# A change to a kernel

A Trainium2 kernel in raw Bass. Each change is traced through the code before it is run; then its result is given, and at the end why.

## The inputs

From the reference program:

~~~python
D_MODEL = 1024
BATCH = 1
SEQ = 256
DEPTH = 2
N_A_LAYERS = DEPTH // 2
N_B_LAYERS = DEPTH - N_A_LAYERS
EPS = 1e-6
PLE_DIM = 256
D_FF = ((8 * D_MODEL // 3 + 255) // 256) * 256
A_KEY_DIM = 128
A_HEADS = D_MODEL // A_KEY_DIM
A_VAL_DIM = D_MODEL // A_HEADS
A_WIDTH = A_HEADS * A_KEY_DIM
A_CHUNK = 64
B_HEADS = 16
B_NOPE = 128
B_ROPE = 64
B_VDIM = 128
B_Q_LORA = 512
B_KV_LORA = 256
Q_BLOCK = 128
ROPE_THETA = 10000.0
HEAD_DIM = 64
MOBA_HEADS = D_MODEL // (2 * HEAD_DIM)
NSA_HEADS = D_MODEL // (2 * HEAD_DIM)
NSA_KV_GROUPS = 2
NSA_HPG = NSA_HEADS // NSA_KV_GROUPS
MOBA_BLOCK = 256
MOBA_TOPK = 3
CMP_LEN = 32
CMP_STRIDE = 16
SLC_BLOCK = 64
SLC_TOPN = 16
WINDOW = 512
Q_CHUNK = 128
RMS_EPS = 1e-6
NEG = -1e9
FORCE_BONUS = 1e4
MOBA_W = MOBA_HEADS * HEAD_DIM
NSA_W = NSA_HEADS * HEAD_DIM
KV_W = NSA_KV_GROUPS * HEAD_DIM
SPLITS = [MOBA_W] * 4 + [NSA_W] + [KV_W] * 6 + [3 * NSA_HEADS] + [NSA_W]
D_IN = sum(SPLITS)
_drawn_inputs = setup_inputs
def setup_inputs(seed=0):
    out = dict(first_inputs(seed))
    for name, value in second_inputs(seed + 1).items():
        if name != "x":
            out[name + "_2"] = value
    return out
def setup_inputs(seed=0):
    import zlib
    import numpy as np
    out = dict(_drawn_inputs(seed))
    spreads = {}
    factors = {'a_out_gain': 4.461,
     'kv_norm_in': 8.0,
     'kv_latent_norm': 8.0,
     'b_q_norm': 8.0,
     'b_ada_2': 2.849,
     'pe_k_2': 8.0}
    for name, (base, spread) in spreads.items():
        noise = np.random.default_rng([zlib.crc32(name.encode()), seed]).standard_normal(out[name].shape)
        drawn = base * np.exp(spread * noise) if base else spread * noise
        out[name] = __import__('jax').numpy.asarray(drawn.astype(out[name].dtype))
    for name, factor in factors.items():
        out[name] = (out[name] * factor).astype(out[name].dtype)
    return out
~~~

## The kernel

This version passes the check below. Parts that the changes do not touch are left out, as marked.

~~~python
import numpy as np
import concourse.bass as bass
from concourse import mybir
F32 = mybir.dt.float32
F32R = mybir.dt.float32r
BF16 = mybir.dt.bfloat16
I32 = mybir.dt.int32
U32 = mybir.dt.uint32
ACT = mybir.ActivationFunctionType
ALU = mybir.AluOpType
AX = mybir.AxisListType
P = 128
T = 256
TB = T // P
D = 1024
KD = D // P
# ... lines 17 to 25 left out
AHEAD = NSLOT - 1
# ... lines 27 to 31 left out
HEADS_B = 16
NOPE, ROPE, VDIM = 128, 64, 128
SCALE_B = float((NOPE + ROPE) ** -0.5)
HEADS_C = 8
# ... lines 36 to 75 left out
        self.at, self.count, self.last = at, {}, None
# ... lines 77 to 79 left out
        self.last = (sem, n)
# ... lines 81 to 85 left out
        self.last = (sem, self.count[sem.name])
def chunk_table():
    first, n = {}, 0
    sizes = []
    for f, after in ((0, [("hgrn", 16), ("aout", 4)]), (1, [("ple0", 5), ("kvd", 2)]),
                     (2, [("dq", 2), ("kvup", 4), ("uq", 8), ("bout", 8)]), (3, [("ple1", 5)])):
# ... lines 92 to 95 left out
        first[name] = n
# ... lines 97 to 99 left out
def build(nc, io, known):
    at = {}
    first, n_chunks = chunk_table()
    used = {first["kvd"] + 1: (HC, 0)}
    parts = {first["kvd"] + 1: (2, 0)}
# ... lines 105 to 116 left out
    sem = {n: nc.alloc_semaphore(n) for n in names}
    landed = [[sem[f"landed{r}{h}"] for h in range(2)] for r in range(NRAW)]
    hi_ready, lo_ready, pe_groups = sem["hi_ready"], sem["lo_ready"], sem["pe_groups"]
    act_steps, dve_steps, pool_steps = sem["act_steps"], sem["dve_steps"], sem["pool_steps"]
    gate_scaled, up_scaled, silu_ready = sem["gate_scaled"], sem["up_scaled"], sem["silu_ready"]
    hidden_ready, hidden_hi, hidden_lo = sem["hidden_ready"], sem["hidden_hi"], sem["hidden_lo"]
    def when(name):
        s, n = known[name] if known else ("pe_groups", 1)
        return sem[s], n
    base = [(nc.sbuf_base + 63) // 64 * 64]
    def fixed(name, shape, dt=F32):
        size = int(np.prod(shape[1:])) * 4
        t = nc.alloc_sbuf_tensor_at(name, shape, dt, offset=base[0])
        base[0] += (size + 63) // 64 * 64
        return t
    w_raw = fixed("w_raw", [P, NRAW, CH])
    w_at = base[0]
    w_hi = fixed("w_hi", [P, NSLOT, CH], F32R)
    w_lo = fixed("w_lo", [P, NSLOT, CH], F32R)
    X = fixed("X", [P, KD, T])
    sq_at = base[0]
    sq = fixed("sq", [P, KD, T])
    rs = fixed("rs", [P, T])
    std = fixed("std", [P, T])
    ones = fixed("ones", [P, P])
    const = fixed("const", [P, C_N])
    ident_bf = fixed("ident_bf", [P, P], BF16)
    caus_bf = fixed("caus_bf", [P, P], BF16)
    cos = fixed("cos", [P, T])
    sin = fixed("sin", [P, T])
    col0 = fixed("col0", [P, 104])
# ... lines 148 to 155 stand in the diff
    oml = fixed("oml", [P, KD])
    small = fixed("small", [P, 64])
    rst = fixed("rst", [P, TB])
    csf = fixed("csf", [P, KD])
    mods = fixed("mods", [P, 2, 24])
    gpre = fixed("gpre", [P, KD])
# ... lines 162 to 169 stand in the diff
        def place(name, shape, dt=F32):
            size = int(np.prod(shape[1:])) * 4
            t = nc.alloc_sbuf_tensor_at(name, shape, dt, offset=pos[0])
            pos[0] += (size + 63) // 64 * 64
            assert pos[0] <= nc.sbuf_usable_end, (name, pos[0])
            return t
        return place, pos
    place, _ = at_offset(region)
    xtok = place("xtok", [P, TB, D])
    vrow0 = place("vrow0", [P, P])
    place, _ = at_offset(latent_at)
# ... lines 181 to 187 left out
    place, _ = at_offset(region)
# ... lines 189 to 196 left out
    place, _ = at_offset(region)
# ... lines 198 to 202 left out
    hg_g = place("hg_g", [P, KD, T])
    hg_f0 = place("hg_f0", [P, KD, T])
    hg_f = [hg_f0, sq]
    hg_s = place("hg_s", [P, KD, 2, P])
# ... lines 207 to 215 stand in the diff
    ptl = place("ptl", [P, 2, T], F32R)
    place, _ = at_offset(region)
    pp = place("pp", [P, KD, T])
    pg = place("pg", [P, KD, T])
# ... lines 220 to 222 left out
    place, _ = at_offset(sq_at + 2 * T * 4)
# ... lines 224 to 227 left out
    place, posn = at_offset(region)
    oh_at = posn[0]
    qn = place("qn", [P, HEADS_B, T])
    ol_at = posn[0]
    kn = place("kn", [P, HEADS_B, T])
    qr = place("qr", [P, HEADS_B // 2, T])
# ... lines 234 to 241 stand in the diff
    rs2 = place("rs2", [P, T])
    std2 = place("std2", [P, T])
    place, _ = at_offset(oh_at)
    oh = place("oh", [P, HEADS_B, T], F32R)
    place, _ = at_offset(ol_at)
    ol = place("ol", [P, HEADS_B, T], F32R)
    place, _ = at_offset(temp_at)
# ... lines 249 to 252 left out
    place, _ = at_offset(sq_at)
    ptB = place("ptB", [P, 2, 2, 3 * P])
    place, posn = at_offset(region)
# ... lines 256 to 281 left out
    place, _ = at_offset(temp_at)
# ... lines 283 to 291 left out
    place, _ = at_offset(latent_at)
    kc2 = place("kc2", [P, 2, GROUPS, T])
    place, _ = at_offset(y_at)
    y2 = place("y2", [P, KD, T])
    place, _ = at_offset(sq_at)
    bias = place("bias", [P, HEADS_C, T], BF16)
    place, _ = at_offset(sq_at + HEADS_C * T * 2)
    gates_f = place("gates_f", [24, T])
    twin = [nc.alloc_psum_tensor(f"twin{i}", [P, 2, 512], F32) for i in range(4)]
    bank = [twin[i // 2][:, i % 2, :] for i in range(8)]
    ident = const[:, C_IDENT:C_IDENT + P]
    def g_norm(l, g):
        return lambda k: col0[:, (l * 4 + g) * KD + k:(l * 4 + g) * KD + k + 1]
    def g_kv(k):
        return col0[:, 81 + k:82 + k]
    def g_latent(k):
        return col0[:, 89 + k:90 + k]
    def g_q(k):
        return col0[:, 91 + k:92 + k]
    def g_final(k):
        return col0[:, 95 + k:96 + k]
    out_gain = col0[:, 80:81]
    def sums_bank(s):
        if s in (4, 8):
            return {4: 6, 8: 2}[s]
        return 4 if s in (0, 2, 6, 10, 12) else 3
    def rep(ap, n):
        shape = list(ap.shape)
        return ap.unsqueeze(1).to_broadcast([shape[0], n] + shape[1:])
    def two(ap):
        return ap.rearrange("p (a n) -> p a n", a=2)
    def f32(ap):
        return ap.bitcast(F32)
    def half_columns(c, h):
        return slice(HC * h, HC * h + (used[c][h] or 8)) if c in used else slice(HC * h, HC * (h + 1))
# ... lines 327 to 329 left out
    WIN = ([("qm", j) for j in range(2)] + [("km", j) for j in range(2)] + [("vm", j) for j in range(2)]
           + [("zm", j) for j in range(2)] + [("qn", j) for j in range(2)]
           + [("kcvc", 0), ("kskw", 0)] + [("zn", j) for j in range(2)] + [("gl", 0), ("vsvw", 0)])
    ITEMS = [("cmp", 0, False, False)] + [("moba", m, True, True) for m in range(4)]
# ... lines 334 to 338 left out
    def _(sp):
        def half_free(c, h, i2=0):
            if c >= NRAW:
                sp.wait_ge(lo_ready, 2 * (c - NRAW) + h + 1 + i2)
# ... lines 343 to 444 left out
    def _(pool):
        did = Steps(at)
# ... lines 447 to 450 left out
        def modulation(f):
            l = f // 2
            pool.wait_ge(*when({0: ("x", 0, 3), 1: ("x", 2, 3), 2: ("x", 4, 3), 3: ("x", 6, 3)}[f]))
            for k in range(KD):
                for part in range(MOD_PARTS):
                    n = MOD_PARTS * (KD * f + k) + part
                    if n >= 2:
                        pool.wait_ge(sem["mod_steps"], n - 1)
                    col = 256 * MOD * (f % 2) + MOD_COLS * part
                    pool.dma_start(mod_raw[:, n % 2, :], io["w_ada_2"][l][P * k:P * (k + 1), col:col + MOD_COLS]).then_inc(sem[f"mod_landed{n % 2}"], 16)
                if f == 1 and k == 1:
                    turns_of_angles()
                if f == 1 and k == 2:
                    reduce_angles()
                if f == 1 and k == 3:
                    quarter_turn()
# ... lines 467 to 554 left out
    def _(act):
        did = Steps(at)
        A = nc.scalar.activation
# ... lines 558 to 568 left out
        def hi(c, it=None, halves=(0, 1)):
            if c >= n_chunks:
                return
            i2 = 0 if it is None else 32 * it
            i4 = 0 if it is None else 4 * it
            for h in halves:
                act.wait_ge(landed[c % NRAW][h], 16 * landings[c][h] + i2)
                if c >= NSLOT and h == 0:
                    act.wait_ge(pe_groups, when(("chunk", c - NSLOT))[1] + i4)
                cols = half_columns(c, h)
                A(w_hi[:, c % NSLOT, cols], w_raw[:, c % NRAW, cols], ACT.Copy).then_inc(*did(hi_ready))
        def high(nu, v, gain, m, xh=xh):
# ... lines 581 to 732 left out
        def ple(l, nu, v, s):
# ... lines 734 to 741 left out
            if l == 1:
                act.wait_ge(*when("gain_c"))
                A(small[:, GAIN_C:GAIN_C + KD], small[:, GAIN_C:GAIN_C + KD], ACT.Sqrt).then_inc(*did(act_steps, "gain_r"))
# ... lines 745 to 754 left out
                A(small[:, EPS2 - 1:EPS2], small[:, EPS2:EPS2 + 1], ACT.Sqrt).then_inc(*did(act_steps))
# ... lines 756 to 764 left out
        def last_squares(m):
            act.wait_ge(*when(("x", 8, m)))
            for k in (2 * m, 2 * m + 1):
                A(sq[:, k, :], X[:, k, :], ACT.Square, scale=small[:, GAIN_C + k:GAIN_C + k + 1]).then_inc(*did(act_steps, ("sq", 8, m)))
        def plain_squares(m):
            pair_ = slice(2 * m, 2 * m + 2)
            A(sq_f[:, pair_, :], X[:, pair_, :], ACT.Square).then_inc(*did(act_steps, ("sq", 9, m)))
        ple(0, 4, 3, 3)
        act.wait_ge(*when(("sums", 3)))
        for m in range(4):
            A(sq[:, 2 * m:2 * m + 2, :], X[:, 2 * m:2 * m + 2, :], ACT.Square).then_inc(*did(act_steps, ("sq", 4, m)))
        def latent_squares():
            act.wait_ge(*when("ck"))
            A(sq[:, 0:2, :], ck[:, :, :], ACT.Square).then_inc(*did(act_steps, "cksq"))
        def latent_split(q):
            if q == 1:
                act.wait_ge(*when("cksum"))
                A(std[:, :], bank[2][:, 0:T], ACT.Sqrt, bias=eps[:, :], scale=1.0 / 256).then_inc(*did(act_steps, "ckstd"))
            else:
                act.wait_ge(*when("ckn"))
                A(ckh[:, :, :], ck[:, :, :], ACT.Copy).then_inc(*did(act_steps, "ckh"))
        ffn(2, 6, 4, g_norm(1, 0), 4, ("chunk", first["kvd"] - 1), [first["kvd"] + 1 + AHEAD], latent_squares, latent_split, True, first["kvd"] + AHEAD)
        norm(7, 5, g_norm(1, 1), 5, ("chunk", first["out2"] - 1), [first["dq"] - 1 + AHEAD])
        c0 = first["dq"]
        for j in range(2):
            if j == 0:
# ... lines 791 to 812 stand in the diff
            if i >= 3:
                act.wait_ge(*when(("pt", item[:-1] + (i - 3,))))
            for h in range(2):
                for t in range(TB):
                    n = (t + 1) * P
                    if item[0] == "c":
                        src = bank[b0 + h][:, t * P:t * P + n]
                    else:
                        src = bank[b0 + t][:, h * n:(h + 1) * n]
                    A(s[:, h, t * P:t * P + n], src, ACT.Exp, bias=nm[:, 2 * t + h:2 * t + h + 1],
                      accum_out=den[:, 2 * t + h:2 * t + h + 1]).then_inc(*did(act_steps, ("exps", item)))
        def probs_t(item, buf):
            act.wait_ge(*when(("pt", item)))
            A(buf[:, :, :], twin[2][:, :, 0:3 * P], ACT.Copy).then_inc(*did(act_steps, ("ptcopy", item)))
        for i in range(8):
# ... lines 828 to 830 left out
            if i >= 2:
                act.wait_ge(*when(("ob", i - 2)))
                A(oh[:, 2 * (i - 2):2 * (i - 2) + 2, :], two(bank[6 + i % 2][:, :]), ACT.Copy).then_inc(*did(act_steps, ("oh", "b", i - 2)))
            hi(first["bout"] + i // 2, None, [i % 2])
        probs_t(("b", 7), ptB[:, 1])
        for i in (6, 7):
            act.wait_ge(*when(("ob", i)))
            A(oh[:, 2 * i:2 * i + 2, :], two(bank[6 + i % 2][:, :]), ACT.Copy).then_inc(*did(act_steps, ("oh", "b", i)))
# ... lines 839 to 842 left out
        def squares(v, s):
            for m in range(4):
# ... lines 845 to 847 left out
                A(sq[:, 2 * m:2 * m + 2, :], X[:, 2 * m:2 * m + 2, :], ACT.Square).then_inc(*did(act_steps, ("sq", s, m)))
            root(s)
        act.wait_ge(*when(("sums", 8)))
        act.wait_ge(*when(("rs", 7)))
        A(std[:, :], bank[sums_bank(8)][:, 0:T], ACT.Sqrt, bias=small[:, EPS2:EPS2 + 1], scale=1.0 / D).then_inc(*did(act_steps, ("std", 8)))
        hi(first["win0"] + 1)
        for l in range(2):
# ... lines 855 to 858 left out
            for k in range(KD):
                act.wait_ge(*when(("xn", l, k)))
                A(xh[:, k, :], sq[:, k, :], ACT.Identity, bias=mods[:, l, k:k + 1]).then_inc(*did(act_steps, ("xh", nu, k)))
# ... lines 862 to 885 left out
            def tail(i):
# ... lines 887 to 890 left out
                A(ptK[:, :], bank[4][:, 0:T], ACT.Copy).then_inc(*did(act_steps, ("ptcopy", item)))
            def y_hi(i):
                kind, m, start, stop = ITEMS[i]
                if stop:
                    k = m if kind == "moba" else 4 + m
                    act.wait_ge(*when(("y", l, k)))
                    A(xh[:, k, :], yC[:, k % 2, :], ACT.Copy).then_inc(*did(act_steps, ("yh", l, k)))
# ... lines 898 to 914 left out
            A(small[:, EPS2 - 1:EPS2], small[:, EPS2:EPS2 + 1], ACT.Sqrt).then_inc(*did(act_steps))
            s += 1
            for j in range(4):
                act.wait_ge(*when(("wout", l, j)))
                A(sq[:, 2 * j:2 * j + 2, :], two(bank[j][:, :]), ACT.Square).then_inc(*did(act_steps, ("sq", s, j)))
# ... lines 920 to 923 left out
        A(stdT[:, :], bank[4][:, 0:TB], ACT.Sqrt, bias=eps[:, :], scale=1.0 / D).then_inc(*did(act_steps, "stdT"))
    @block.tensor
    def _(pe):
        did = Steps(at)
        mm = nc.tensor.matmul
        release = {}
        def take(b):
            if b in release:
                pe.wait_ge(*when(release[b]))
        def keep_clock(n, b=7):
            take(b)
            for _ in range(n):
                mm(bank[b][:, 0:T], ones[:, :], const[:, 0:T], start=True, stop=True)
        def in_step(b):
            nc.tensor.transpose(bank[b][:, 0:P], ident, ident)
        def three(out, lhs, rhs, start, stop, skip=False):
# ... lines 940 to 945 stand in the diff
        def sums(s):
            b = sums_bank(s)
            take(b)
            tiles = 2 if s in FOLDED else KD
            for k in range(tiles):
                pe.wait_ge(*when(("folded", s) if s in FOLDED else ("sq", s, k // 2)))
                last = mm(bank[b][:, 0:T], ones[:, :], sq[:, k, :], start=(k == 0), stop=(k == tiles - 1))
            last.then_inc(*did(pe_groups, ("sums", s)))
            release[b] = ("std", s)
        def sums_pair(s, m, sq=sq):
# ... lines 956 to 958 left out
            pe.wait_ge(*when(("sq", s, m)))
            for k in (2 * m, 2 * m + 1):
                last = mm(bank[b][:, 0:T], ones[:, :], sq[:, k, :], start=(k == 0), stop=(k == KD - 1))
# ... lines 962 to 964 left out
        def as_they_come(b, w, waits, xs=(xh, xl), halves_of=None):
            for k in range(KD):
                if halves_of is not None and k % 4 == 0:
                    pe.wait_ge(lo_ready, 2 * halves_of + 1 + k // 4)
                pe.wait_ge(*when(waits(k)))
# ... lines 970 to 973 left out
        def mod_sums(f, b, part, parts):
            if part == 0:
                take(b)
                pe.wait_ge(sem["mod_steps"], MOD_PARTS * KD * (f + 1))
            for n in range(2 * MOD * part // parts, 2 * MOD * (part + 1) // parts):
                last = mm(bank[b][:, n:n + 1], mod_acc[:, n * P:(n + 1) * P], ones[:, 0:1], start=True, stop=True)
            if part == parts - 1:
                last.then_inc(*did(pe_groups, ("modsum", f)))
                release[b] = ("mod", f)
        def columns(c, b, xs, waits, name, tiles=2, kd=KD, width=256, mods_of=None):
            take(b)
            by_halves = waits is None and (kd, width) == (KD, 256)
            if not by_halves:
                pe.wait_ge(lo_ready, 2 * (c + 1))
            w = split(c, (kd, width))
            if waits is not None:
                last = as_they_come(b, w, waits, xs)
            else:
                for n in range(tiles):
                    for k in range(kd):
                        if by_halves and n == 0 and k % (KD // 2) == 0:
                            pe.wait_ge(lo_ready, 2 * c + 1 + k // (KD // 2))
                        last = three(bank[b][:, n * T:(n + 1) * T], [a[:, k, n * P:(n + 1) * P] for a in w],
                                     [a[:, k, :] for a in xs], k == 0, k == kd - 1)
                        if mods_of is not None and kd * n + k < kd * tiles - 1:
                            mod_sums(*mods_of, kd * n + k, kd * tiles - 1)
            last.then_inc(*did(pe_groups, name))
            at[("chunk", c)] = at[name]
        def tokens(c, b, xs, name, cols, kd=KD, width=256):
# ... lines 1003 to 1012 left out
        xs = (xh, xl)
        def xwait(nu):
            return lambda k: ("xl", nu, k)
# ... lines 1016 to 1097 left out
        release[4] = ("col", 0)
# ... lines 1099 to 1136 left out
        release[3] = "rst_copy"
# ... lines 1138 to 1147 left out
        def level(n):
            L, f = LEVELS[n], hg_f[n % 2]
            for m in range(2):
# ... lines 1151 to 1153 left out
                for i in range(8):
                    h, t = 4 * m + i // 2, i % 2
                    keys = f[:, h, t * P:(t + 1) * P]
                    queries = keys.rearrange("p (b two n) -> p b two n", two=2, n=L)[:, :, 1, :]
# ... lines 1158 to 1179 left out
        for m in range(4):
            pe.wait_ge(*when(("cross_in", m // 2)))
            take(4 + m)
            for n in range(2):
# ... lines 1184 to 1186 left out
                mm(o[:, 0:P], v[0], hg_s[:, h, 0, :], start=True, stop=True)
                mm(o[:, P:T], v[0], hg_x[:, h, :], start=True, stop=False)
                last = mm(o[:, P:T], v[1], hg_s[:, h, 1, :], start=False, stop=True)
            last.then_inc(*did(pe_groups, ("o", m)))
            release[4 + m] = ("og1", m)
        for m in range(4):
            take(m)
            pe.wait_ge(*when(("osq", m)))
            mm(bank[m][:, :], ones[:, :], sq[:, 2 * m:2 * m + 2, :].rearrange("p a n -> p (a n)"), start=True, stop=True).then_inc(*did(pe_groups, ("osum", m)))
            release[m] = ("oln", m)
# ... lines 1197 to 1204 stand in the diff
            for k in range(2):
                for t in range(TB):
                    last = nc.tensor.transpose(bank[2][:, k * T + t * P:k * T + t * P + P], ptok[:, l, t, k * P:(k + 1) * P], ident)
            last.then_inc(*did(pe_groups, ("ptin", l)))
            release[2] = ("pt", l)
        ffn(1, 3, 2, positions, lambda: embedding(0))
        def ple(l, nu, v, s):
            c = first[f"ple{l}"]
            pe.wait_ge(lo_ready, 2 * (c + 1))
            pe.wait_ge(*when(("ptl", l)))
            w = split(c, (2, D))
            for m in range(4):
                take(m)
                for n in (2 * m, 2 * m + 1):
                    for k in range(2):
                        last = three(bank[m][:, (n % 2) * T:(n % 2 + 1) * T], [a[:, k, n * P:(n + 1) * P] for a in w],
# ... lines 1221 to 1224 left out
            for j in range(4):
                columns(c + 1 + j, 4 + j, xs, xwait(nu) if j == 0 else None, ("pgate", l, j), mods_of=(1, 2) if (l, j) == (0, 2) else None)
# ... lines 1227 to 1232 left out
        columns(c, 4, xs2, xwait(5), "kd0")
        release[4] = "ck"
        take(5)
        pe.wait_ge(lo_ready, 2 * (c + 2))
        w = split(c + 1, (KD, P))
        for k in range(KD):
            last = three(bank[5][:, 0:T], [a[:, k, :] for a in w], [a[:, k, :] for a in xs2], k == 0, k == KD - 1)
        last.then_inc(*did(pe_groups, ("chunk", c + 1)))
        release[5] = "kr"
        sums(4)
        def latent_sums():
            take(2)
            pe.wait_ge(*when("cksq"))
            for k in range(2):
                last = mm(bank[2][:, 0:T], ones[:, :], sq[:, k, :], start=(k == 0), stop=(k == 1))
            last.then_inc(*did(pe_groups, "cksum"))
            release[2] = "ckstd"
            take(3)
            pe.wait_ge(*when("kr"))
            mm(bank[3][:, 0:T], const[:, C_PERM:C_PERM + P], kr[:, :], start=True, stop=True).then_inc(*did(pe_groups, "krswap"))
# ... lines 1253 to 1260 stand in the diff
        for u in range(4):
# ... lines 1262 to 1293 stand in the diff
            release[b] = ("q_sin", u)
        for u in range(8):
# ... lines 1296 to 1316 stand in the diff
        def transposes(item, p):
            for h in range(2):
                take(4 + h)
            pe.wait_ge(*when(("probs", item)))
# ... lines 1321 to 1325 left out
        def scores_b(i):
            pe.wait_ge(*when(("qr", i)))
            b0 = 2 * (i % 2)
            for t in range(TB):
                b = b0 + t
# ... lines 1331 to 1354 left out
        def bout(q, ns=range(KD)):
# ... lines 1356 to 1358 left out
            pe.wait_ge(lo_ready, 2 * (c0 + q + 1))
            pe.wait_ge(*when(("ol", "b", q)))
# ... lines 1361 to 1412 left out
        for l in range(2):
# ... lines 1414 to 1480 left out
            def scores_c(i):
                kind, m, _, _ = ITEMS[i]
                g = m // 2
                q = qm if kind == "moba" else qs
                b0 = 2 * (i % 2)
# ... lines 1486 to 1498 left out
                keys = {"moba": km[:, m], "slc": ksd[:, g], "win": kwd[:, g]}[kind]
# ... lines 1500 to 1604 left out
    def _(dve):
        did = Steps(at)
        V = nc.vector
# ... lines 1608 to 1614 left out
        def low(nu, gain, m, xh=xh, xl=xl):
            for k in (2 * m, 2 * m + 1):
                dve.wait_ge(*when(("xh", nu, k)))
                V.scalar_tensor_tensor(xl[:, k, :], X[:, k, :], gain(k), f32(xh[:, k, :]), ALU.mult, ALU.subtract).then_inc(*did(dve_steps, ("xl", nu, k)))
# ... lines 1619 to 1627 left out
        def add_ffn(f, v):
            def add(m):
# ... lines 1630 to 1637 left out
        def modulation(f, b=2):
            dve.wait_ge(*when(("modsum", f)))
            n = slice(2 * MOD * f, 2 * MOD * (f + 1))
            V.tensor_tensor(mods[:, :, :].rearrange("p l n -> p (l n)")[:, n], bank[b][:, 0:2 * MOD], col1[:, n], ALU.add).then_inc(*did(dve_steps, ("mod", f)))
# ... lines 1642 to 1796 left out
        def factors(n, only=(0, 1)):
            L = LEVELS[n] if n < 7 else P
# ... lines 1799 to 1811 left out
        def merge(n, only=None):
            L = LEVELS[n]
            mask = const[:, C_LVL + n * P // 2:C_LVL + (n + 1) * P // 2].bitcast(U32).rearrange("p (b n) -> p b n", n=L)
            for m in range(2) if only is None else (only,):
# ... lines 1816 to 1818 left out
                V.copy_predicated(right, rep(mask, 8), bank[2 * (n % 2) + m][:, :].rearrange("p (x b n) -> p x b n", x=8, n=L)).then_inc(*did(dve_steps, (("merge", n), m)))
        def gates_in(j, b):
            dve.wait_ge(*when(("pg", j)))
            V.tensor_tensor(hg_g[:, 2 * j:2 * j + 2, :], two(b[:, :]), rep(rs[:, :], 2), ALU.mult).then_inc(*did(dve_steps, ("g", j)))
# ... lines 1823 to 1845 left out
        for m in range(3):
            pair_ = slice(2 * m, 2 * m + 2)
            dve.wait_ge(*when(("osq", m)))
            V.scalar_tensor_tensor(hg_b[:, pair_, :], two(bank[4 + m][:, :]), out_gain, hg_g[:, pair_, :], ALU.mult, ALU.mult).then_inc(*did(dve_steps, ("og1", m)))
        def out_lo(m):
            pair_ = slice(2 * m, 2 * m + 2)
            dve.wait_ge(*when(("oh", m)))
            V.tensor_tensor(hg_ol[:, pair_, :], hg_b[:, pair_, :], f32(hg_oh[:, pair_, :]), ALU.subtract).then_inc(*did(dve_steps, ("ol", m)))
        for m in range(3):
            pair_ = slice(2 * m, 2 * m + 2)
            dve.wait_ge(*when(("ors", m)))
            dve.wait_ge(*when(("og1", m)))
            V.tensor_tensor(hg_b[:, pair_, :], hg_b[:, pair_, :], hg_a[:, pair_, :], ALU.mult).then_inc(*did(dve_steps, ("og", m)))
        dve.wait_ge(*when(("ors", 3)))
        V.scalar_tensor_tensor(hg_b[:, 6:8, :], two(bank[7][:, :]), out_gain, hg_a[:, 6:8, :], ALU.mult, ALU.mult).then_inc(*did(dve_steps, ("og1", 3)))
# ... lines 1861 to 1864 left out
        dve.wait_ge(*when(("gate_sg", 3)))
        V.tensor_tensor(hg_b[:, 6:8, :], hg_b[:, 6:8, :], hg_g[:, 6:8, :], ALU.mult).then_inc(*did(dve_steps, ("og", 3)))
        out_lo(3)
        lo(c0 + 14 + AHEAD)
# ... lines 1869 to 1875 stand in the diff
        def after_aout():
            for m in range(3):
                low(3, g_norm(0, 2), m)
            add_aout(3)
# ... lines 1880 to 1889 left out
        def ple(l, nu, v, s):
# ... lines 1891 to 1895 left out
            def finish(j):
                pair_ = slice(2 * j, 2 * j + 2)
                dve.wait_ge(*when(("pgs", l, j)))
                V.tensor_tensor(pg[:, pair_, :], pg[:, pair_, :], pp[:, pair_, :], ALU.mult).then_inc(*did(dve_steps))
                dve.wait_ge(*did.last)
                V.tensor_tensor(X[:, pair_, :], X[:, pair_, :], pg[:, pair_, :], ALU.add).then_inc(*did(dve_steps, ("x", v + 1, j)))
            def normed(j):
                dve.wait_ge(*when(("pgate", l, j)))
                V.tensor_tensor(pg[:, 2 * j:2 * j + 2, :], two(bank[4 + j][:, :]), rep(rs[:, :], 2), ALU.mult).then_inc(*did(dve_steps, ("pg", l, j)))
# ... lines 1905 to 1907 left out
            if l == 1:
# ... lines 1909 to 1916 left out
                for m in (2, 3):
                    pair_ = slice(2 * m, 2 * m + 2)
                    dve.wait_ge(*when(("x", 8, m)))
                    V.tensor_tensor(sq_f[:, pair_, :], X[:, pair_, :], X[:, pair_, :], ALU.mult).then_inc(*did(dve_steps, ("sq", 9, m)))
# ... lines 1921 to 1932 left out
        def latent():
            dve.wait_ge(*when("kd0"))
            V.tensor_tensor(ck[:, :, :], two(bank[4][:, :]), rep(rs[:, :], 2), ALU.mult).then_inc(*did(dve_steps, "ck"))
            dve.wait_ge(*when(("chunk", first["kvd"] + 1)))
            V.tensor_tensor(kr[:, :], bank[5][:, 0:T], rs[:, :], ALU.mult).then_inc(*did(dve_steps, "kr"))
# ... lines 1938 to 1940 left out
        def latent_split(q):
            if q == 3:
                dve.wait_ge(*when("ckh"))
                V.tensor_tensor(ckl[:, :, :], ck[:, :, :], f32(ckh[:, :, :]), ALU.subtract).then_inc(*did(dve_steps, "ckl"))
# ... lines 1945 to 1951 left out
            V.tensor_tensor(kr_t[:, 1, :], bank[3][:, 0:T], sin[:, :], ALU.mult).then_inc(*did(dve_steps, "kr_sin"))
            dve.wait_ge(*did.last)
            for h in range(2):
                rows_ = slice(h * ROPE, (h + 1) * ROPE)
                V.tensor_tensor(krz[rows_, h, :], kr_t[rows_, 0, :], kr_t[rows_, 1, :], ALU.add).then_inc(*did(dve_steps))
        def third_norm():
            for m in range(4):
                low(6, g_norm(1, 0), m)
                if m == 1:
                    lo(first["kvd"] + AHEAD)
            lo(first["kvd"] + 1 + AHEAD)
        ffn(2, 6, 4, g_norm(1, 0), 4, (), latent, latent_split, third_norm)
        norm(7, g_norm(1, 1), [first["dq"] - 1 + AHEAD], add_ffn(2, 5))
        for j in range(2):
            if j == 0:
                lo(first["dq"] + AHEAD)
                lo(first["dq"] + 1 + AHEAD)
# ... lines 1969 to 1981 stand in the diff
                dve.wait_ge(*did.last)
                for k in range(4):
                    V.scalar_tensor_tensor(cq[:, k, :], cq[:, k, :], g_q(k), rs2[:, :], ALU.mult, ALU.mult).then_inc(*did(dve_steps, ("cqn", k)))
        for k in range(4):
            dve.wait_ge(*when(("cqh", k)))
            V.tensor_tensor(cql[:, k, :], cq[:, k, :], f32(cqh[:, k, :]), ALU.subtract).then_inc(*did(dve_steps, ("cql", k)))
# ... lines 1988 to 1994 stand in the diff
        for u in range(8):
# ... lines 1996 to 2006 stand in the diff
        def maxima(item, b0, nm):
            for t in range(TB):
                dve.wait_ge(*when(("s", item, t)))
                V.tensor_reduce(nm[:, 2 * t:2 * t + 2], two(bank[b0 + t][:, 0:2 * (t + 1) * P]), AX.X, ALU.max, negate=True).then_inc(*did(dve_steps, ("max", item)))
        def maxima_b(i):
            maxima(("b", i), 2 * (i % 2), nmB[:, i % 3])
        def weigh(item, s, den, rd):
# ... lines 2014 to 2017 left out
            scale(item, s, rd)
        def scale(item, s, rd):
# ... lines 2020 to 2023 left out
        def out_b(i):
            dve.wait_ge(*when(("oh", "b", i)))
            V.tensor_tensor(ol[:, 2 * i:2 * i + 2, :], two(bank[6 + i % 2][:, :]), f32(oh[:, 2 * i:2 * i + 2, :]), ALU.subtract).then_inc(*did(dve_steps, ("ol", "b", i)))
# ... lines 2027 to 2039 left out
        def add_bout(m):
            dve.wait_ge(*when(("bout", m)))
            V.tensor_tensor(X[:, 2 * m:2 * m + 2, :], X[:, 2 * m:2 * m + 2, :], two(bank[m][:, :]), ALU.add).then_inc(*did(dve_steps, ("x", 6, m)))
        ffn(3, 8, 6, g_norm(1, 2), 6, (), None, lambda q: embedding(1, q), lambda: norm(8, g_norm(1, 2), [first["in3"] - 1 + AHEAD], add_bout))
        V.tensor_tensor(small[:, GAIN_C:GAIN_C + KD], col0[:, 95:95 + KD], col0[:, 95:95 + KD], ALU.mult).then_inc(*did(dve_steps))
        dve.wait_ge(*did.last)
        V.tensor_scalar(small[:, GAIN_C:GAIN_C + KD], small[:, GAIN_C:GAIN_C + KD], EPS, None, ALU.add).then_inc(*did(dve_steps, "gain_c"))
        ple(1, 9, 7, 7)
        for l in range(2):
            nu, v, s, c0 = 10 + 2 * l, 9 + l, 9 + 2 * l, first[f"win{l}"]
            V.scalar_tensor_tensor(gpre[:, :], mods[:, l, 8:16], 1.0, col1[:, 48 + 8 * l:56 + 8 * l], ALU.add, ALU.mult).then_inc(*did(dve_steps))
            V.tensor_tensor(gpost[:, :], mods[:, l, 16:24], col1[:, 64 + 8 * l:72 + 8 * l], ALU.mult).then_inc(*did(dve_steps))
            if l == 0:
                dve.wait_ge(*did.last)
                V.tensor_tensor(gpre[:, :], gpre[:, :], col0[:, 95:95 + KD], ALU.mult).then_inc(*did(dve_steps))
            inv(s if l else 8)
            dve.wait_ge(*when(("sums", s if l else 8)))
            def scaled(k):
                V.scalar_tensor_tensor(sq[:, k, :], X[:, k, :], gpre[:, k:k + 1], rs[:, :], ALU.mult, ALU.mult).then_inc(*did(dve_steps, ("xn", l, k)))
# ... lines 2059 to 2064 left out
                V.scalar_tensor_tensor(xl[:, k, :], sq[:, k, :], mods[:, l, k:k + 1], f32(xh[:, k, :]), ALU.add, ALU.subtract).then_inc(*did(dve_steps, ("xl", nu, k)))
# ... lines 2066 to 2153 left out
            def weigh_c(i):
                kind, m, _, _ = ITEMS[i]
# ... lines 2156 to 2178 left out
            def gated(i):
                kind, m, _, stop = ITEMS[i]
# ... lines 2181 to 2186 left out
            def gated_lo(i):
                kind, m, _, stop = ITEMS[i]
# ... lines 2189 to 2222 left out
            if l == 0:
                inv(s + 1)
                def normed(j):
                    pair_ = slice(2 * j, 2 * j + 2)
                    V.tensor_tensor(y2[:, pair_, :], y2[:, pair_, :], rep(rs[:, :], 2), ALU.mult).then_inc(*did(dve_steps, ("yn", j)))
                normed(0)
                for j in range(4):
                    if j < 3:
                        normed(j + 1)
                    pair_ = slice(2 * j, 2 * j + 2)
# ... lines 2233 to 2256 left out
def kernel(**inputs):
# ... lines 2258 to 2266 left out
    _, counts = program({})
    nc, _ = program(counts)
    r = _run(nc, [arrays], core_ids=[0])
    return r.results[0]["out_0"]
~~~

## The check

Each version is built for the chip and then run in the instruction-level simulator with its race detector on. The run must end, and the outputs must be finite and agree with the reference within bounds. A version can fail by a data race, a semaphore race, a deadlock, NaN or inf, wrong values, a read of memory that it has not written, or a refusal by the build. The simulator fills memory that was never written with NaN and refuses most reads of bytes that still belong to an earlier tile.

## Change 1, to the kernel above

~~~diff
--- before.py
+++ after.py
@@ -148,8 +148,8 @@
     col1 = fixed("col1", [P, 88])
     col2 = fixed("col2", [P, 64])
     latent_at = base[0]
-    ckh = fixed("ckh", [P, 2, T], F32R)
-    ckl = fixed("ckl", [P, 2, T], F32R)
+    ckx = fixed("ckx", [P, 2, 2, T], F32R)
+    ckl, ckh = ckx[:, :, 0, :], ckx[:, :, 1, :]
     krz = fixed("krz", [P, 2, T])
     eps = fixed("eps", [P, 1])
     lb = fixed("lb", [P, KD])
@@ -162,8 +162,8 @@
     gpost = fixed("gpost", [P, KD])
     ptok = fixed("ptok", [P, 2, TB, T])
     base[0] += (OPERAND_STEP - (base[0] - w_at)) % 512
-    xh = fixed("xh", [P, KD, T], F32R)
-    xl = fixed("xl", [P, KD, T], F32R)
+    xx = fixed("xx", [P, KD, 2, T], F32R)
+    xl, xh = xx[:, :, 0, :], xx[:, :, 1, :]
     region = base[0]
     def at_offset(start):
         pos = [start]
@@ -207,9 +207,8 @@
     hg_x = place("hg_x", [P, KD, P])
     hg_t = place("hg_t", [P, KD])
     place, _ = at_offset(region + KD * T * 4)
-    hg_oh = place("hg_oh", [P, KD, T], F32R)
-    place, _ = at_offset(region + 3 * KD * T * 4)
-    hg_ol = place("hg_ol", [P, KD, T], F32R)
+    hg_o = place("hg_o", [P, 3, KD, T], F32R)
+    hg_ol, hg_oh = hg_o[:, 0], hg_o[:, 2]
     place, _ = at_offset(region + 2 * KF * T * 4)
     pt = place("pt", [P, 2, T])
     pth = place("pth", [P, 2, T], F32R)
@@ -234,8 +233,8 @@
     vb = place("vb", [P, TB, HEADS_B * VDIM])
     temp_at = posn[0]
     cq = place("cq", [P, 4, T])
-    cqh = place("cqh", [P, 4, T], F32R)
-    cql = place("cql", [P, 4, T], F32R)
+    cqx = place("cqx", [P, 4, 2, T], F32R)
+    cql, cqh = cqx[:, :, 0, :], cqx[:, :, 1, :]
     place, _ = at_offset(sq_at)
     qr_t = place("qr_t", [P, 2, T])
     qraw = place("qraw", [P, 2, T])
@@ -791,22 +790,34 @@
                 hi(c0 + AHEAD)
                 hi(c0 + 1 + AHEAD)
                 root(5)
+            act.wait_ge(*when(("dq", j)))
+            A(cq[:, 2 * j:2 * j + 2, :], twin[2 + j][:, :, 0:T], ACT.Copy).then_inc(*did(act_steps, ("cqlow", j)))
             act.wait_ge(*when(("cq", j)))
             A(sq[:, 2 * j:2 * j + 2, :], cq[:, 2 * j:2 * j + 2, :], ACT.Square).then_inc(*did(act_steps, ("cqsq", j)))
         for u in range(4):
             hi(first["kvup"] + u + AHEAD)
+            for n in range(2):
+                act.wait_ge(*when(("k", u, n)))
+                A(kn[:, 4 * u + 2 * n:4 * u + 2 * n + 2, :], twin[n][:, :, 0:T], ACT.Copy).then_inc(*did(act_steps, ("knlow", u, n)))
             for b in range(TB):
                 act.wait_ge(*when(("v", u, b)))
-                A(vb[:, b, 512 * u:512 * u + 512], bank[4 * (u % 2) + 2 + b][:, :], ACT.Copy).then_inc(*did(act_steps, ("vb", u, b)))
+                A(vb[:, b, 512 * u:512 * u + 512], bank[4 + 2 * (u % 2) + b][:, :], ACT.Copy).then_inc(*did(act_steps, ("vb", u, b)))
             if u == 0:
                 act.wait_ge(*when("cqsum"))
-                A(std2[:, :], bank[4][:, 0:T], ACT.Sqrt, bias=eps[:, :], scale=1.0 / 512).then_inc(*did(act_steps, "cqstd"))
+                A(std2[:, :], bank[6][:, 0:T], ACT.Sqrt, bias=eps[:, :], scale=1.0 / 512).then_inc(*did(act_steps, "cqstd"))
             if u == 1:
                 for j in range(4):
                     act.wait_ge(*when(("cqn", j)))
                     A(cqh[:, j, :], cq[:, j, :], ACT.Copy).then_inc(*did(act_steps, ("cqh", j)))
-        for u in range(8 - AHEAD):
-            hi(first["uq"] + u + AHEAD)
+        for u in range(8):
+            if u < 8 - AHEAD:
+                hi(first["uq"] + u + AHEAD)
+            act.wait_ge(*when(("qnope", u)))
+            A(qn[:, 2 * u:2 * u + 2, :], twin[2 * (u % 2)][:, :, 0:T], ACT.Copy, scale=SCALE_B).then_inc(*did(act_steps, ("qnlow", u)))
+            act.wait_ge(*when(("chunk", first["uq"] + u)))
+            if u >= 2:
+                act.wait_ge(*when(("qr", u - 2)))
+            A(qraw[:, u % 2, :], bank[2 + u % 2][:, 0:T], ACT.Copy, scale=SCALE_B).then_inc(*did(act_steps, ("qrlow", u)))
         def exps(item, b0, s, nm, den):
             act.wait_ge(*when(("max", item)))
             i = item[-1]
@@ -940,6 +951,24 @@
             mm(out, lhs[1], rhs[0], start=start, stop=False, skip_group_check=skip)
             mm(out, lhs[0], rhs[1], start=False, stop=False, skip_group_check=skip)
             return mm(out, lhs[0], rhs[0], start=False, stop=stop, skip_group_check=skip)
+        def joined(b, w, x, start, stop):
+            mm(b[:, 0:T], w[1], x[:, 1, :], start=start, stop=False, skip_group_check=True)
+            return mm(b[:, :], w[0], x, start=False, stop=stop, skip_group_check=True)
+        def columns_joined(c, b, x, waits, name, mods_of=None):
+            w = split(c, (KD, 256))
+            for n in range(2):
+                take(b + n)
+            for i in range(2 * KD):
+                n, k = (i // KD, i % KD) if waits is None else (i % 2, i // 2)
+                if n == 0 and k % 4 == 0:
+                    pe.wait_ge(lo_ready, 2 * c + 1 + k // 4)
+                if waits is not None and n == 0:
+                    pe.wait_ge(*when(waits(k)))
+                last = joined(bank[b + n], [a[:, k, n * P:(n + 1) * P] for a in w], x[:, k], k == 0, k == KD - 1)
+                if mods_of is not None and i < 2 * KD - 1:
+                    mod_sums(*mods_of, i, 2 * KD - 1)
+            last.then_inc(*did(pe_groups, name))
+            at[("chunk", c)] = at[name]
         def split(c, k, cols=None):
             pair = [slot(w, c, k) for w in (w_hi, w_lo)]
             return pair
@@ -1197,8 +1226,10 @@
         columns(c0 + 15, 0, xs, None, ("pg", 3))
         release[0] = ("g", 3)
         for j in range(4):
-            columns(first["aout"] + j, 4 + j, (hg_oh, hg_ol), (lambda k: ("ol", k // 2)) if j == 0 else None, ("aout", j))
-            release[4 + j] = ("x", 2, j)
+            columns_joined(first["aout"] + j, 4 + 2 * (j % 2), hg_o[:, 0::2].rearrange("p a k n -> p k a n"),
+                           (lambda k: ("ol", k // 2)) if j == 0 else None, ("aout", j))
+            for n in range(2):
+                release[4 + 2 * (j % 2) + n] = ("x", 2, j)
         def embedding(l):
             pe.wait_ge(sem["ple_landed"], 32)
             take(2)
@@ -1253,8 +1284,9 @@
             release[3] = "kr_sin"
         ffn(2, 6, None, None, latent_sums)
         for j in range(2):
-            columns(first["dq"] + j, 4 + j, xs, xwait(7) if j == 0 else None, ("dq", j), mods_of=(2, 7) if j else None)
-            release[4 + j] = ("cq", j)
+            columns_joined(first["dq"] + j, 4 + 2 * j, xx, xwait(7) if j == 0 else None, ("dq", j), mods_of=(2, 2) if j else None)
+            for n in range(2):
+                release[4 + 2 * j + n] = ("cqa", j)
             if j == 1:
                 sums(5)
         pe.wait_ge(*when("ckl"))
@@ -1262,32 +1294,31 @@
             c = first["kvup"] + u
             pe.wait_ge(lo_ready, 2 * (c + 1))
             w = split(c, (2, D))
-            b0 = 4 * (u % 2)
+            b0 = 4 + 2 * (u % 2)
             for n in range(2):
-                take(b0 + n)
                 for h in (2 * n, 2 * n + 1):
+                    take(h)
                     for k in range(2):
-                        last = three(bank[b0 + n][:, (h % 2) * T:(h % 2 + 1) * T], [a[:, k, h * 256:h * 256 + P] for a in w],
-                                     [ckh[:, k, :], ckl[:, k, :]], k == 0, k == 1)
+                        last = joined(bank[h], [a[:, k, h * 256:h * 256 + P] for a in w], ckx[:, k], k == 0, k == 1)
+                    release[h] = ("kn", u, n)
                 last.then_inc(*did(pe_groups, ("k", u, n)))
-                release[b0 + n] = ("kn", u, n)
             for t in range(TB):
-                take(b0 + 2 + t)
+                take(b0 + t)
                 for k in range(2):
                     vw = [a[:, k, :].rearrange("p (h e) -> p h e", h=4)[:, :, NOPE:NOPE + VDIM] for a in w]
-                    last = three(bank[b0 + 2 + t][:, :], [a[:, k, t * P:(t + 1) * P] for a in (ckh, ckl)], vw, k == 0, k == 1)
+                    last = three(bank[b0 + t][:, :], [a[:, k, t * P:(t + 1) * P] for a in (ckh, ckl)], vw, k == 0, k == 1)
                 last.then_inc(*did(pe_groups, ("v", u, t)))
-                release[b0 + 2 + t] = ("vb", u, t)
+                release[b0 + t] = ("vb", u, t)
             at[("chunk", c)] = at[("v", u, 1)]
             if u == 0:
-                take(4)
+                take(6)
                 for k in range(4):
                     pe.wait_ge(*when(("cqsq", k // 2)))
-                    last = mm(bank[4][:, 0:T], ones[:, :], sq[:, k, :], start=(k == 0), stop=(k == 3))
+                    last = mm(bank[6][:, 0:T], ones[:, :], sq[:, k, :], start=(k == 0), stop=(k == 3))
                 last.then_inc(*did(pe_groups, "cqsum"))
-                release[4] = "cqstd"
+                release[6] = "cqstd"
         def swap(u):
-            b = 4 + u % 2
+            b = 6 + u % 2
             take(b)
             pe.wait_ge(*when(("qraw", u)))
             mm(bank[b][:, 0:T], const[:, C_PERM:C_PERM + P], qraw[:, u % 2, :], start=True, stop=True).then_inc(*did(pe_groups, ("qswap", u)))
@@ -1296,21 +1327,21 @@
             c = first["uq"] + u
             pe.wait_ge(lo_ready, 2 * (c + 1))
             w = split(c, (4, 384))
-            b0 = 2 * (u % 2)
-            take(b0)
+            b0 = 4 * (u % 2)
             for h in range(2):
+                take(b0 + h)
                 for k in range(4):
                     if u == 0 and h == 0:
                         pe.wait_ge(*when(("cql", k)))
-                    last = three(bank[b0][:, h * T:(h + 1) * T], [a[:, k, h * NOPE:(h + 1) * NOPE] for a in w],
-                                 [cqh[:, k, :], cql[:, k, :]], k == 0, k == 3)
+                    last = joined(bank[b0 + h], [a[:, k, h * NOPE:(h + 1) * NOPE] for a in w], cqx[:, k], k == 0, k == 3)
+                release[b0 + h] = ("qn", u)
             last.then_inc(*did(pe_groups, ("qnope", u)))
-            release[b0] = ("qn", u)
-            take(b0 + 1)
+            b = 2 + u % 2
+            take(b)
             for k in range(4):
-                last = three(bank[b0 + 1][:, 0:T], [a[:, k, 2 * NOPE:] for a in w], [cqh[:, k, :], cql[:, k, :]], k == 0, k == 3)
+                last = joined(bank[b], [a[:, k, 2 * NOPE:] for a in w], cqx[:, k], k == 0, k == 3)
             last.then_inc(*did(pe_groups, ("chunk", c)))
-            release[b0 + 1] = ("qraw", u)
+            release[b] = ("qraw", u)
             if u >= 1:
                 swap(u - 1)
         swap(7)
@@ -1869,7 +1900,10 @@
         lo(c0 + 15 + AHEAD)
         def add_aout(j):
             dve.wait_ge(*when(("aout", j)))
-            V.tensor_tensor(X[:, 2 * j:2 * j + 2, :], X[:, 2 * j:2 * j + 2, :], two(bank[4 + j][:, :]), ALU.add).then_inc(*did(dve_steps, ("x", 2, j)))
+            x = X[:, 2 * j:2 * j + 2, :]
+            V.tensor_tensor(x, x, twin[2 + j % 2][:, :, 0:T], ALU.add).then_inc(*did(dve_steps))
+            dve.wait_ge(*did.last)
+            V.tensor_tensor(x, x, twin[2 + j % 2][:, :, T:2 * T], ALU.add).then_inc(*did(dve_steps, ("x", 2, j)))
         for j in range(3):
             lo(first["aout"] + j + AHEAD)
             add_aout(j)
@@ -1969,13 +2003,19 @@
                 inv(5)
             dve.wait_ge(*when(("dq", j)))
             if j == 1:
-                modulation(2, 7)
-            V.tensor_tensor(cq[:, 2 * j:2 * j + 2, :], two(bank[4 + j][:, :]), rep(rs[:, :], 2), ALU.mult).then_inc(*did(dve_steps, ("cq", j)))
+                modulation(2, 2)
+            pair_ = slice(2 * j, 2 * j + 2)
+            dve.wait_ge(*when(("cqlow", j)))
+            V.tensor_tensor(cq[:, pair_, :], cq[:, pair_, :], twin[2 + j][:, :, T:2 * T], ALU.add).then_inc(*did(dve_steps, ("cqa", j)))
+            dve.wait_ge(*did.last)
+            V.tensor_tensor(cq[:, pair_, :], cq[:, pair_, :], rep(rs[:, :], 2), ALU.mult).then_inc(*did(dve_steps, ("cq", j)))
         for u in range(4):
             lo(first["kvup"] + u + AHEAD)
             for n in range(2):
                 dve.wait_ge(*when(("k", u, n)))
-                V.tensor_copy(kn[:, 4 * u + 2 * n:4 * u + 2 * n + 2, :], two(bank[4 * (u % 2) + n][:, :])).then_inc(*did(dve_steps, ("kn", u, n)))
+                keys = kn[:, 4 * u + 2 * n:4 * u + 2 * n + 2, :]
+                dve.wait_ge(*when(("knlow", u, n)))
+                V.tensor_tensor(keys, keys, twin[n][:, :, T:2 * T], ALU.add).then_inc(*did(dve_steps, ("kn", u, n)))
             if u == 0:
                 dve.wait_ge(*when("cqstd"))
                 V.reciprocal(rs2[:, :], std2[:, :]).then_inc(*did(dve_steps))
@@ -1988,7 +2028,7 @@
         def rotate(u):
             dve.wait_ge(*when(("qswap", u)))
             dve.wait_ge(*did.last)
-            V.tensor_tensor(qr_t[:, 1, :], bank[4 + u % 2][:, 0:T], sin[:, :], ALU.mult).then_inc(*did(dve_steps, ("q_sin", u)))
+            V.tensor_tensor(qr_t[:, 1, :], bank[6 + u % 2][:, 0:T], sin[:, :], ALU.mult).then_inc(*did(dve_steps, ("q_sin", u)))
             V.tensor_tensor(qr_t[:, 0, :], qraw[:, u % 2, :], cos[:, :], ALU.mult).then_inc(*did(dve_steps))
             dve.wait_ge(*did.last)
             V.tensor_tensor(qr[:, u, :], qr_t[:, 0, :], qr_t[:, 1, :], ALU.add).then_inc(*did(dve_steps, ("qr", u)))
@@ -1996,11 +2036,14 @@
             if u + AHEAD < 8:
                 lo(first["uq"] + u + AHEAD)
             dve.wait_ge(*when(("qnope", u)))
-            V.tensor_scalar(qn[:, 2 * u:2 * u + 2, :], two(bank[2 * (u % 2)][:, :]), SCALE_B, None, ALU.mult).then_inc(*did(dve_steps, ("qn", u)))
+            queries = qn[:, 2 * u:2 * u + 2, :]
+            dve.wait_ge(*when(("qnlow", u)))
+            V.scalar_tensor_tensor(queries, twin[2 * (u % 2)][:, :, T:2 * T], SCALE_B, queries, ALU.mult, ALU.add).then_inc(*did(dve_steps, ("qn", u)))
             dve.wait_ge(*when(("chunk", first["uq"] + u)))
             if u >= 2:
                 dve.wait_ge(*when(("qr", u - 2)))
-            V.tensor_scalar(qraw[:, u % 2, :], bank[2 * (u % 2) + 1][:, 0:T], SCALE_B, None, ALU.mult).then_inc(*did(dve_steps, ("qraw", u)))
+            dve.wait_ge(*when(("qrlow", u)))
+            V.scalar_tensor_tensor(qraw[:, u % 2, :], bank[2 + u % 2][:, T:2 * T], SCALE_B, qraw[:, u % 2, :], ALU.mult, ALU.add).then_inc(*did(dve_steps, ("qraw", u)))
             if u >= 1:
                 rotate(u - 1)
         rotate(7)
~~~

### Trace

**Step 1. The diff, hunk by hunk.**
- `ckh`/`ckl` become interleaved views of `ckx [P,2,2,T]`: lo is index 0, hi is index 1.
- `xh`/`xl` become views of `xx [P,KD,2,T]`, same order.
- `hg_oh`/`hg_ol` become slots 2 and 0 of `hg_o [P,3,KD,T]`, so they trade places.
- `cqh`/`cql` become views of `cqx [P,4,2,T]`.
- ACT gains `cqlow`, `knlow`, `qnlow`, `qrlow`. `vb` reads banks 4+2(u%2)+b; `cqstd` reads bank 6.
- PE gains `joined` and `columns_joined`, with `skip_group_check=True`.
- aout uses banks 4,5 and 6,7 alternately.
- dq uses 4,5 then 6,7; mod 2 moves to bank 2.
- kvup keys use banks 0..3, values 4..7, `cqsum` bank 6; swap moves to 6 + u%2.
- uq uses banks 0,1 or 4,5, and rope bank 2 + u%2.
- DVE adds the high halves in `add_aout`, `cq`, `kn`, `qn`, `qraw`; `rotate` reads 6 + u%2.

**Step 2. Sizes and views.** `ckx` is 2·2·256·4 = 4096 B, the former 2048+2048. `xx` is 16384 B, the former pair. `cqx` is 8192 B, likewise. `hg_o` starts at region+8192 and ends at region+32768, where the old `hg_ol` ended. Later fixed addresses do not move. Each F32R view still receives F32R writes from ACT and DVE.

**Step 3. Arithmetic of `joined`.** The first matmul puts w_lo·x_hi in columns 0:256; the second puts w_hi·(x_lo, x_hi) in 0:512. Low columns hold wl·xh + wh·xl, high columns wh·xh: the three products of `three`. For `hg_o[:, 0::2].rearrange("p a k n -> p k a n")`, index 0 is lo and index 1 is slot 2, hi. The aout order matches.

**Step 4. Do columns 256:512 accumulate onto stale data?** At k=0 only the narrow matmul has `start=True`. The Trainium skill's PSUM page states that such a matmul clears the written bits of the whole 2 KiB bank on its quadrants, and that a later matmul without it overwrites where the bit is clear. The wide matmul therefore adds in 0:256 and overwrites in 256:512. Each group has a bank to itself, so the n=0/n=1 interleave of `i % 2` clears nothing of the other. Output is 512 fp32, exactly one bank. A 3-D moving operand with a 2-D output also occurs in the `vw` matmul of the passing kernel.

**Step 5. `columns_joined` waits.** With waits, i=0,1 give k=0 for both n; `lo_ready` 2c+1 is awaited at k=0, 2c+2 at k=4, and `waits(k)` before n=0. Without waits, i=0..7 are n=0 and the same two counts occur. i=15 ends the n=1 group, and `last.then_inc` on it covers both groups. Mod parts run i=0..14 with 15 parts, so part 14 signals `modsum`.

**Step 6. aout.** j=0 takes 4,5 (`og1` 0,1); j=1 takes 6,7 (`og1` 2,3); j=2 takes 4,5 on `("x",2,0)`; j=3 takes 6,7 on `("x",2,1)`. DVE adds `twin[2 + j % 2]`, which is exactly those banks, and the second add waits on `did.last` before reading X. The name `("x",2,j)` is on the second add. Bank 6 is now freed by x 3, and `after_aout` reaches that add after three `low` calls, which need ACT's `xh`, not a PE group.

**Step 7. The swapped `hg_oh`.** Its new bytes are slot 3 of the region, and the tenants are in left-out lines. Could ACT write them too early? `("og",m)` for m<3 waits on `("ors",m)`, which comes from `osum`. PE issues every `osum` after all four `o` groups, and matmuls complete in order on that engine, so PE's attention reads are over. The exact ACT line issuing `oh` is left out; its value depends on `og`. If slot 3 were `hg_g`, pair m has already been consumed when `og` m is done. No printed line shows a conflict.

**Step 8. dq.** PE issues dq 0 (banks 4,5), dq 1 (6,7), then `sums(5)` in bank 3. Does ACT's `root(5)` before `cqlow` block PE? dq 1 does not take a bank freed by `cqlow`, so sums 5 arrives. ACT copies low columns after `dq`; DVE waits `cqlow` before reading the high columns of the same banks, so the bank is never read by both at once. `cqa` frees both banks, and it follows ACT's read through that wait. The multiply waits `did.last`; ACT squares after `("cq",j)`. Mod 2 writes bank 2 and DVE reads `modulation(2, 2)`; `release[2] = ("mod", 2)` guards kvup.

**Step 9. kvup.** u=0: keys 0..3, values 4,5 after `cqa 0`, `cqsum` in 6 after `cqa 1`. u=1: values 6,7, where 6 waits `cqstd`. u=2: 4,5 after `vb` 0. u=3: 6,7 after `vb` 1. ACT's bank expression gives the same numbers. `twin[0]` holds heads 0,1 and `twin[1]` holds 2,3, matching `4 * u + 2 * n`. DVE waits `knlow` before its add, and `("kn",u,n)` frees both banks. ACT at u=1 waits `cqn`, which DVE issues in its u=0 block after `cqstd`; no circle forms.

**Step 10. uq.** u=0: banks 0,1 and 2; u=1: 4,5 and 3; u=2: 0,1 after `qn 0` and bank 2 after `qraw 0`; u=7: 4,5, 3. `twin[2 * (u % 2)]` is 0,1 or 4,5. Swaps use 6,7, first taken after `vb` 3. Scaling is applied to both parts: `scale=SCALE_B` in ACT, and PSUM·SCALE_B + queries in DVE, with one PSUM input.

**Step 11. Can the added ACT waits close a circle?** ACT u=2 waits `qr 0`. That needs DVE's `rotate(0)` at u=1, which needs `qswap 0`, issued by PE after uq 1, which needs `qraw 0`. DVE's u=1 part needs `qrlow 1`, which ACT issues before u=2. `hi(uq+u+AHEAD)` needs chunk uq+u-1, already consumed in that iteration's predecessor. For u=7, ACT waits `qr 5`, from DVE at u=6. All advance. The `qr` u-2 wait also covers the overwrite of `qraw[:, u % 2]` against PE's swap and DVE's cosine read.

**Step 12. Moved writers of shared bytes.** ACT now first writes `cq`, `kn`, `qn`, `qraw`. Each write follows a PE group (`dq`, `k`, `qnope`, chunk). dq itself waited for DVE's `xl` 7, so earlier region users are behind it. `qraw` covers sq tiles 2,3; PE read them in `cqsum`, before uq in order. `vb` for later PE reads is still covered: `swap(0)` and `swap(1)` take banks 6 and 7 on `vb` 3.

**Step 13. Weighing.** The riskiest new access is the wide matmul into columns 256:512 without its own start, closed by the whole-bank clear of `start=start` at k=0. Next are the split ACT/DVE reads of one bank, closed by `cqlow`, `knlow`, `qnlow`, `qrlow`. What remains is the unseen tenant of `hg_oh`'s new bytes and unseen uses of the interleaved views. The forecast is a pass.

Verdict before the run: it passes the check (chance of passing: 82 in 100).

### Result

The version passed the check. It also gave the right result on a Trainium2 chip.

## Why change 1 passed

A near version was refused by the build:

~~~text
AssertionError: tensor_tensor: in0 and in1 cannot both be in PSUM; an instruction reads at most one non-scalar input from PSUM (copy one to SBUF first)
  line 2295, in kernel: _, counts = program({})
  line 2294, in program: return nc, build(nc, io, known)
  line 1623, in build: @block.vector
  line 1997, in _: V.tensor_tensor(cq[:, pair_, :], twin[2 + j][:, :, 0:T], twin[2 + j][:, :, T:2 * T], ALU.add).then_inc(*did(dve_steps, ("cqa", j)))
~~~

From that version to this one (the hunks that bear on the fault; 2 others are left out):

~~~diff
--- before.py
+++ after.py
@@ -791,8 +791,13 @@
                 hi(c0 + 1 + AHEAD)
                 root(5)
+            act.wait_ge(*when(("dq", j)))
+            A(cq[:, 2 * j:2 * j + 2, :], twin[2 + j][:, :, 0:T], ACT.Copy).then_inc(*did(act_steps, ("cqlow", j)))
             act.wait_ge(*when(("cq", j)))
             A(sq[:, 2 * j:2 * j + 2, :], cq[:, 2 * j:2 * j + 2, :], ACT.Square).then_inc(*did(act_steps, ("cqsq", j)))
         for u in range(4):
             hi(first["kvup"] + u + AHEAD)
+            for n in range(2):
+                act.wait_ge(*when(("k", u, n)))
+                A(kn[:, 4 * u + 2 * n:4 * u + 2 * n + 2, :], twin[n][:, :, 0:T], ACT.Copy).then_inc(*did(act_steps, ("knlow", u, n)))
             for b in range(TB):
                 act.wait_ge(*when(("v", u, b)))
@@ -805,6 +810,13 @@
                     act.wait_ge(*when(("cqn", j)))
                     A(cqh[:, j, :], cq[:, j, :], ACT.Copy).then_inc(*did(act_steps, ("cqh", j)))
-        for u in range(8 - AHEAD):
-            hi(first["uq"] + u + AHEAD)
+        for u in range(8):
+            if u < 8 - AHEAD:
+                hi(first["uq"] + u + AHEAD)
+            act.wait_ge(*when(("qnope", u)))
+            A(qn[:, 2 * u:2 * u + 2, :], twin[2 * (u % 2)][:, :, 0:T], ACT.Copy, scale=SCALE_B).then_inc(*did(act_steps, ("qnlow", u)))
+            act.wait_ge(*when(("chunk", first["uq"] + u)))
+            if u >= 2:
+                act.wait_ge(*when(("qr", u - 2)))
+            A(qraw[:, u % 2, :], bank[2 + u % 2][:, 0:T], ACT.Copy, scale=SCALE_B).then_inc(*did(act_steps, ("qrlow", u)))
         def exps(item, b0, s, nm, den):
             act.wait_ge(*when(("max", item)))
@@ -1995,5 +2006,6 @@
                 modulation(2, 2)
             pair_ = slice(2 * j, 2 * j + 2)
-            V.tensor_tensor(cq[:, pair_, :], twin[2 + j][:, :, 0:T], twin[2 + j][:, :, T:2 * T], ALU.add).then_inc(*did(dve_steps, ("cqa", j)))
+            dve.wait_ge(*when(("cqlow", j)))
+            V.tensor_tensor(cq[:, pair_, :], cq[:, pair_, :], twin[2 + j][:, :, T:2 * T], ALU.add).then_inc(*did(dve_steps, ("cqa", j)))
             dve.wait_ge(*did.last)
             V.tensor_tensor(cq[:, pair_, :], cq[:, pair_, :], rep(rs[:, :], 2), ALU.mult).then_inc(*did(dve_steps, ("cq", j)))
@@ -2002,10 +2014,11 @@
             for n in range(2):
                 dve.wait_ge(*when(("k", u, n)))
-                V.tensor_tensor(kn[:, 4 * u + 2 * n:4 * u + 2 * n + 2, :], twin[n][:, :, 0:T], twin[n][:, :, T:2 * T], ALU.add).then_inc(*did(dve_steps, ("kn", u, n)))
+                keys = kn[:, 4 * u + 2 * n:4 * u + 2 * n + 2, :]
+                dve.wait_ge(*when(("knlow", u, n)))
+                V.tensor_tensor(keys, keys, twin[n][:, :, T:2 * T], ALU.add).then_inc(*did(dve_steps, ("kn", u, n)))
             if u == 0:
                 dve.wait_ge(*when("cqstd"))
                 V.reciprocal(rs2[:, :], std2[:, :]).then_inc(*did(dve_steps))
                 dve.wait_ge(*did.last)
-                dve.wait_ge(*when("gain_q"))
                 for k in range(4):
                     V.scalar_tensor_tensor(cq[:, k, :], cq[:, k, :], g_q(k), rs2[:, :], ALU.mult, ALU.mult).then_inc(*did(dve_steps, ("cqn", k)))
@@ -2024,10 +2037,12 @@
                 lo(first["uq"] + u + AHEAD)
             dve.wait_ge(*when(("qnope", u)))
-            parts = twin[2 * (u % 2)]
-            V.tensor_tensor(qn[:, 2 * u:2 * u + 2, :], parts[:, :, 0:T], parts[:, :, T:2 * T], ALU.add).then_inc(*did(dve_steps, ("qn", u)))
+            queries = qn[:, 2 * u:2 * u + 2, :]
+            dve.wait_ge(*when(("qnlow", u)))
+            V.scalar_tensor_tensor(queries, twin[2 * (u % 2)][:, :, T:2 * T], SCALE_B, queries, ALU.mult, ALU.add).then_inc(*did(dve_steps, ("qn", u)))
             dve.wait_ge(*when(("chunk", first["uq"] + u)))
             if u >= 2:
                 dve.wait_ge(*when(("qr", u - 2)))
-            V.tensor_tensor(qraw[:, u % 2, :], bank[2 + u % 2][:, 0:T], bank[2 + u % 2][:, T:2 * T], ALU.add).then_inc(*did(dve_steps, ("qraw", u)))
+            dve.wait_ge(*when(("qrlow", u)))
+            V.scalar_tensor_tensor(qraw[:, u % 2, :], bank[2 + u % 2][:, T:2 * T], SCALE_B, qraw[:, u % 2, :], ALU.mult, ALU.add).then_inc(*did(dve_steps, ("qraw", u)))
             if u >= 1:
                 rotate(u - 1)
~~~

`joined` leaves each dq, key and query result as two halves of one PSUM bank: columns 0:256 hold the two small products and 256:512 the large one. They must be added, and both halves lie in PSUM. This is where the change could most easily have broken. The near version added them directly on the Vector engine, as `twin[2 + j][:, :, 0:T], twin[2 + j][:, :, T:2 * T]`, and the builder stopped there: "an instruction reads at most one non-scalar input from PSUM". The rule comes from the message. The Trainium skill's PSUM page gives it too, and adds that the chip reads the second input as zeros without an error.

This version has ACT copy the low half to SBUF first (`cqlow`, `knlow`, `qnlow`, `qrlow`). DVE then waits, for example on `dve.wait_ge(*when(("cqlow", j)))`, and adds `cq[:, pair_, :]` to the high half, one PSUM input. The same wait orders the SBUF handover and keeps ACT and DVE from reading one bank together. `add_aout` does it with X and two adds in sequence.

The unstarted columns 256:512 are right because the k=0 narrow matmul has `start=start`, which by the same page clears the written bits of the whole bank, so the wide one overwrites there. The simulator and the chip run both gave right values.

The trace in hindsight. Steps 3, 4 and 8 to 11 carry the forecast: the product placement, the whole-bank clear, the bank rotation, and the waits between ACT and DVE. The rule that stopped the near version appears only in step 10, "with one PSUM input", for the uq adds. Steps 6, 8 and 9 do not test it for `add_aout`, `cq` or `kn`, though the printed lines satisfy it. Step 13 credits `cqlow` and its fellows with separating bank reads, not with making the operands legal. Step 7 rested on left-out lines and on an if about `hg_g`. The result settles that doubt for the new `hg_oh` bytes, and the one about unseen uses of the interleaved views.

To carry over. When a change leaves a matmul result as two partial sums in PSUM, check that each Vector add has at most one tensor input from PSUM, and that whoever copies the other half to SBUF is waited for before the add. Check too that the first matmul in each bank clears the written bits for the columns that later matmuls fill.
